# A change to a kernel

A Trainium2 kernel in raw Bass. Each change is traced through the code before it is run; then its result is given, and at the end why.

## The inputs

From the reference program:

~~~python
D_MODEL = 1024
BATCH = 1
SEQ = 512
DEPTH = 1
N_META = 16
EPS = 1e-6
ROPE_THETA = 10000.0
GLA_HEADS = 4
GLA_DK = 64
GLA_DV = 128
GLA_LOWRANK = 16
GLA_GATE_NORM = 16.0
GLA_CHUNK = 64
DSA_HEADS = 8
DSA_HD = 64
IDX_HEADS = 8
IDX_HD = 64
TOPK_MAX = 256
Q_BLOCK = 128
D_FF = 2816
GLA_WIDTH = GLA_HEADS * GLA_DV
DSA_WIDTH = DSA_HEADS * DSA_HD
MIX_WIDTH = GLA_WIDTH + DSA_WIDTH
IN_SIZES = (GLA_HEADS * GLA_DK, GLA_HEADS * GLA_DK, GLA_WIDTH, GLA_WIDTH, GLA_LOWRANK,
            DSA_WIDTH, DSA_WIDTH, DSA_WIDTH, IDX_HEADS * IDX_HD, IDX_HD, IDX_HEADS)
IN_COLS = sum(IN_SIZES)
kernel_name = "hymba_gla_dsa_macaron"
_drawn_inputs = setup_inputs
def setup_inputs(seed: int = 0) -> dict:
    key = jax.random.key(seed)
    ks = jax.random.split(key, 20)
    f32 = jnp.float32
    def w(k, shape, fan_in):
        return jax.random.normal(k, shape, f32) * (fan_in ** -0.5)
    def gain(k, shape):
        return 1.0 + 0.02 * jax.random.normal(k, shape, f32)
    return {
        "x": jax.random.normal(ks[0], (BATCH, SEQ, D_MODEL), f32),
        "meta_tokens": jax.random.normal(ks[1], (N_META, D_MODEL), f32),
        "ffn1_norm": gain(ks[2], (DEPTH, D_MODEL)),
        "ffn1_w_gate": w(ks[3], (DEPTH, D_MODEL, D_FF), D_MODEL),
        "ffn1_w_up": w(ks[4], (DEPTH, D_MODEL, D_FF), D_MODEL),
        "ffn1_w_down": w(ks[5], (DEPTH, D_FF, D_MODEL), D_FF),
        "mix_norm": gain(ks[6], (DEPTH, D_MODEL)),
        "w_in": w(ks[7], (DEPTH, D_MODEL, IN_COLS), D_MODEL),
        "gla_w_a2": w(ks[8], (DEPTH, GLA_LOWRANK, GLA_HEADS * GLA_DK), GLA_LOWRANK),
        "gla_b_a": 0.01 * jax.random.normal(ks[9], (DEPTH, GLA_HEADS * GLA_DK), f32),
        "gla_head_norm": gain(ks[10], (DEPTH, GLA_DV)),
        "w_out": w(ks[11], (DEPTH, MIX_WIDTH, D_MODEL), MIX_WIDTH),
        "ffn2_norm": gain(ks[12], (DEPTH, D_MODEL)),
        "ffn2_w_gate": w(ks[13], (DEPTH, D_MODEL, D_FF), D_MODEL),
        "ffn2_w_up": w(ks[14], (DEPTH, D_MODEL, D_FF), D_MODEL),
        "ffn2_w_down": w(ks[15], (DEPTH, D_FF, D_MODEL), D_FF),
        "final_norm": gain(ks[16], (D_MODEL,)),
    }
def setup_inputs(seed=0):
    import zlib
    import numpy as np
    out = dict(_drawn_inputs(seed))
    spreads = {}
    factors = {'ffn1_norm': 4.279,
     'mix_norm': 2.689,
     'gla_b_a': 8.0,
     'gla_head_norm': 6.431,
     'ffn2_norm': 7.825,
     'final_norm': 2.857}
    for name, (base, spread) in spreads.items():
        noise = np.random.default_rng([zlib.crc32(name.encode()), seed]).standard_normal(out[name].shape)
        drawn = base * np.exp(spread * noise) if base else spread * noise
        out[name] = __import__('jax').numpy.asarray(drawn.astype(out[name].dtype))
    for name, factor in factors.items():
        out[name] = (out[name] * factor).astype(out[name].dtype)
    return out
~~~

## The kernel

This version passes the check below. Parts that the changes do not touch are left out, as marked.

~~~python
import math
from contextlib import ExitStack
import concourse.bass as bass
from concourse import mybir
F32 = mybir.dt.float32
F32R = mybir.dt.float32r
U8 = mybir.dt.uint8
ALU = mybir.AluOpType
ACT = mybir.ActivationFunctionType
AX_X = mybir.AxisListType.X
P = 128
D = 1024
KT = D // P
META, SEQ = 16, 512
TOK = META + SEQ
HALF = TOK // 2
D_FF = 2816
FT = D_FF // P
EPS = 1e-6
GLA_HEADS, DK, DV = 4, 64, 128
HD = 64
HEADS = 8
TOPK = min(256, SEQ // 4)
GATE_NORM = 16.0
RING = 4
# ... lines 26 to 30 left out
FFN_UNITS = 2 * FT + KT * len(GROUPS)
C_GQK, C_GV, C_GR, C_GA, C_DQK, C_DV, C_IQ, C_IK = 0, 512, 1024, 1536, 1552, 2576, 3088, 3600
N_GA, N_IKW, G_COL = 16, HD + HEADS, 96
M_IQ, M_IKW, M_GV, M_DQK, M_DV, M_GQK, M_GR, MIX_UNITS = 0, 4, 5, 9, 17, 21, 25, 29
N_DQK = 8
U_FFN1 = 0
U_MIX = U_FFN1 + FFN_UNITS
U_OUT = U_MIX + MIX_UNITS
U_FFN2 = U_OUT + KT
U_END = U_FFN2 + FFN_UNITS
BLK = [(0, TOPK)] + [(TOPK + 100 * i, 100) for i in range((TOK - TOPK) // 100)]
SEEN = [s + n for s, n in BLK]
MASK_AT = [sum(SEEN[:b]) for b in range(len(BLK))]
WIN = [(w, min(P, TOK - w)) for w in range(0, TOK, P)]
FULL_WIN = TOK // P
LEVELS = [1, 2, 4, 8, 16, 32, 64]
NLV = len(LEVELS) + 1
# ... lines 48 to 55 stand in the diff
    return ap.rearrange("p (a n) -> p a n", a=2)
def tokens_of(norm):
# ... lines 58 to 62 left out
def build(nc, x, meta, ffn1, ffn2, mix_norm, w_in, w_a2, b_a, head_norm, w_out, final_norm,
          cos_t, sin_t, out):
    ctx = ExitStack()
    with ctx:
        def sb(name, shape, dt=F32, scope=ctx):
            return scope.enter_context(nc.sbuf_tensor(name, shape, dt))
        def sem(name):
            return ctx.enter_context(nc.semaphore(name))
        ps = ctx.enter_context(nc.psum_tensor("ps", [P, 8, 512], F32))
        h = sb("h", [P, KT, TOK])
        xh = sb("xh", [P, KT, TOK], F32R)
        xl = sb("xl", [P, KT, TOK], F32R)
# ... lines 75 to 77 left out
        rstd = sb("rstd", [P, TOK])
# ... lines 79 to 81 left out
        ident = sb("ident", [P, P])
        ones = sb("ones", [P, P])
# ... lines 84 to 88 left out
        scrap = sb("scrap", [P, 1])
        n_orow = len(WIN) * GLA_HEADS
        pick = sb("pick", [P, 2 * n_orow - 1])
# ... lines 92 to 96 left out
        pja = sb("pja", [P, 8, TOK])
        iq = sb("iq", [P, 4, TOK])
        sw = sb("sw", [P, 4, TOK])
        pjb = sb("pjb", [P, 8, TOK])
        dv = sb("dv", [P, 5, HEADS * (HD + 1)])
        mask = sb("mask", [P, sum(SEEN)])
# ... lines 103 to 105 left out
        ik, ga = ikga[:, 0, :], ikga[:, 1, :]
        gb = sb("gb", [P, 2, TOK])
        tri = sb("tri", [P, P])
        lvm = sb("lvm", [P, len(LEVELS), P], U8)
        S = t1[:, 0:GLA_HEADS * DV].rearrange("p (g n) -> p g n", g=GLA_HEADS)
# ... lines 111 to 113 left out
        orow = t0[0:len(WIN) * GLA_HEADS, 0:P]
        rout = small[:, 76:80]
        top8 = [small[:, 96:104], small[:, 104:112]]
        elast = small[:, 56:66]
# ... lines 118 to 123 left out
        xa = sb("xa", [P, 2, TOK], F32, gla_scope)
        xb = sb("xb", [P, 2, TOK], F32, gla_scope)
# ... lines 126 to 134 left out
        gq, gk = pja[:, 4:6, :], pja[:, 6:8, :]
        gr = [cs[:, :, :], pjb[:, 6:8, :]]
# ... lines 137 to 145 left out
        w_split = sem("w_split")
        w_used = sem("w_used")
# ... lines 148 to 154 left out
        norm_sum, var_done, inv_done, rstd_done = sem("norm_sum"), sem("var_done"), sem("inv_done"), sem("rstd_done")
# ... lines 156 to 158 left out
        tables_done, pj_kept = sem("tables_done"), sem("pj_kept")
        iw_scaled, ga_scaled = sem("iw_scaled"), sem("ga_scaled")
# ... lines 161 to 164 left out
        v_kept_dve = sem("v_kept_dve")
        tok_turned, tok_kept, v_kept = sem("tok_turned"), sem("tok_kept"), sem("v_kept")
        idx_done, relu_done, acc_done = sem("idx_done"), sem("relu_done"), sem("acc_done")
        top_found, top_taken, mask_done = sem("top_found"), sem("top_taken"), sem("mask_done")
        q_sin, q_cos, q_roped = sem("q_sin"), sem("q_cos"), sem("q_roped")
        z_done, gate_neg, gate_abs, gate_exp, gate_ln, gate_g, gate_cum = (
# ... lines 171 to 178 stand in the diff
            sem("o_sq"), sem("o_sum"), sem("o_var"), sem("o_inv"), sem("o_rstd"), sem("gr_kept"),
            sem("gr_silu"), sem("o_spread"), sem("m_hi"), sem("m_lo"))
# ... lines 181 to 184 left out
        kd_ready, qe_ready, kd_diff, kd_exp, qe_exp, el_exp, s_zero = (
            sem("kd_ready"), sem("qe_ready"), sem("kd_diff"), sem("kd_exp"), sem("qe_exp"), sem("el_exp"),
# ... lines 187 to 189 left out
        at_act, h_early, out_even, sq2_done = sem("at_act"), sem("h_early"), sem("out_even"), sem("sq2_done")
# ... lines 191 to 197 left out
        scrap_done = sem("scrap_done")
# ... lines 199 to 213 left out
        def keep_y(eng, half):
            eng.wait_ge(rstd_done, 4)
            for t in range(4):
                eng.wait_ge(y_turned, 4 * half + t + 1)
                src, dst = ps[:, 4 * half + t, :], xin[:, t, 512 * half:512 * half + 512]
# ... lines 219 to 222 left out
        def swap_r(sp, swap, n):
            sp.wait_ge(pj_kept, 5 + n + 1)
# ... lines 225 to 227 left out
                sp.wait_ge(q_roped, n - 3)
# ... lines 229 to 234 stand in the diff
            n = TOK if TOK % (2 * LEVELS[g - 1]) == 0 else FULL_WIN * P
# ... lines 236 to 241 left out
        STEPS = [(g, ws) for g in range(NLV) for ws in lv_steps(g)]
        def steps_before(g):
            return sum(len(lv_steps(k)) for k in range(g))
        AT_DVE = steps_before(NLV - 2)
# ... lines 246 to 253 stand in the diff
                    pe.wait_ge(var_done, 2)
                if m >= 4:
                    pe.wait_ge(pj_kept, m - 3)
                rows = G_COL + N_GA if m == M_IKW else P
                product(U_MIX + m, 2 * (m % 4), rows, xh, xl, KT,
# ... lines 259 to 265 stand in the diff
                for b, (s, n) in enumerate(blocks):
                    if m0 == M_DV and q == 0 and b in (0, 4):
                        pe.wait_ge(pj_kept, 5 + (6 if b == 0 else 7))
                    for k in range(2):
                        for c, (xx, ww) in enumerate(((xh, wh), (xl, wh), (xh, wl))):
# ... lines 271 to 276 stand in the diff
                d, slot, tile = 2 * pair + dd, H_OUT_U[n] % RING, (k0 + k + 4) % KT
                early = n < 2
                bank = EARLY_BANK[d] if early else OUT_BANK[d]
# ... lines 280 to 284 left out
            def out_step(n, k):
                u = H_OUT_U[n]
                if k == 0:
                    pe.wait_ge(w_split, u + RING + 1)
                for dd in range(2):
                    for c in range(3):
                        mm = out_mm(n, k, dd, c)
                    if n >= 4 and k == 3 and dd == 0:
                        mm.then_inc(out_even, 1)
                if k == 3:
                    mm.then_inc(w_used, 1)
            def out_tiles(n):
# ... lines 297 to 302 left out
                        mm.then_inc(out_even, 1)
# ... lines 304 to 336 stand in the diff
                    for part in range(2):
# ... lines 338 to 363 stand in the diff
                if k == 0:
                    pe.wait_ge(w_split, u + RING + 1)
                    if m == 0:
                        pe.wait_ge(v_kept, 4)
                    else:
                        fill_kept(pe, m - 1)
                mm = product_k(u % RING, 0, P, xh, xl, k, KT, k, 1)
                if k == KT - 1:
                    mm.then_inc(w_used, 1)
# ... lines 373 to 400 left out
            def turn_out(i, t):
# ... lines 402 to 404 left out
                for j in range(4):
                    mm = pe.transpose(ps[:, 4 + t % 2, j * w:(j + 1) * w], onat[0:w, j * P:(j + 1) * P],
# ... lines 407 to 414 stand in the diff
                        values(N_ATT - 1)
                    turn_out(n, t)
                    continue
                if n + 1 < N_ATT:
                    pe.wait_ge(lg_done, n + 1 if n + 1 <= HEADS else n)
                    logits(n + 1)
                if n == 0:
                    pe.wait_ge(v_kept, 7)
# ... lines 423 to 436 stand in the diff
                        mm = product_k(u % RING, bank, P, xh, xl, k, KT, k, 1)
                    if g % 2 == 1:
                        mm.then_inc(w_used, 1)
# ... lines 440 to 451 stand in the diff
                    pe.wait_ge(lv_x, 3 * g)
                for ws in lv_steps(g):
                    if n >= AT_DVE + 3:
                        pe.wait_ge(at_act, n - 2 - AT_DVE)
                    elif n >= 3:
                        pe.wait_ge(at_done, max(n - 2, 5) if n >= 5 else n - 2)
                    for w in ws:
                        s, width = WIN[w]
# ... lines 460 to 465 left out
                        else:
                            for t in range(2):
                                c = 2 * P * (w - ws[0]) + t * width
                                mm = pe.matmul(ps[0:width, lv_bank(n), c:c + width], xbuf[g % 2][:, t, s:s + width],
                                               zq[g % 2][:, t, :, s // 2:(s + width) // 2], start=True, stop=True)
# ... lines 471 to 493 stand in the diff
            pe.wait_ge(picked, 2)
# ... lines 495 to 512 stand in the diff
                for hd in range(GLA_HEADS):
                    t, e = hd // 2, 64 * (hd % 2)
                    o = ps[:, 1 + w % 2, hd * width:(hd + 1) * width]
# ... lines 516 to 527 stand in the diff
                for w, (s, width) in enumerate(WIN):
                    c, skip = GLA_HEADS * w + hd, max(META - s, 0)
                    mm = pe.matmul(ps[:, 1 + hd, s + skip - META:s + width - META],
# ... lines 531 to 537 stand in the diff
                    pe.wait_ge(o_normed, GLA_HEADS)
# ... lines 539 to 548 left out
        def key_view(ap, b):
            return ap if SEEN[b] <= 512 else halves(ap)
        def key_psum(b, w, bank):
            return ps[0:w, bank, 0:SEEN[b]] if SEEN[b] <= 512 else ps[0:w, bank:bank + 2, 0:HALF]
# ... lines 553 to 558 left out
        def qk_bank(n):
            return 6 if n < HEADS else 6 + n % 2
        TURNS = []
        for n_head in range(N_ATT):
            TURNS.append((True, n_head))
# ... lines 564 to 575 stand in the diff
            eng.wait_ge(pt_dve if by_dve(n) else pt_act, n // 2 + 1)
        def turn_free(eng, t):
# ... lines 578 to 595 left out
        def act_mixer(act, hi, prep_hi, root):
# ... lines 597 to 624 left out
            for q in range(1, 4):
                hi(U_MIX + M_GV + q + 2)
            keep_v(gv[:, :, :], M_GV, WIN, RC_WIN, 2)
            for n, (b, hd) in enumerate(INDEX):
                w = BLK[b][1]
# ... lines 630 to 636 stand in the diff
            act.wait_ge(nba_done, 1)
            for t in range(2):
                act.wait_ge(z_done, t + 1)
                z = ps[:, 4 + 2 * t:6 + 2 * t, 0:HALF]
                act.activation(halves(t01[:, t, :]), z, ACT.Relu, scale=-1.0, bias=nba[:, t:t + 1]).then_inc(gate_neg, 1)
# ... lines 642 to 644 left out
            for r in range(N_DQK):
# ... lines 646 to 648 left out
                if r == 1:
                    act.wait_ge(gate_abs, 2)
                    act.activation(gb[:, :, :], gb[:, :, :], ACT.Exp, scale=-1.0).then_inc(gate_exp, 1)
                if r == 2:
                    act.wait_ge(gate_exp, 1)
                    act.activation(gb[:, :, :], gb[:, :, :], ACT.Ln, bias=1.0).then_inc(gate_ln, 1)
            for q in range(4):
# ... lines 656 to 663 stand in the diff
                b, hd, s, w = att_step(n)
                row = lg[0:w, n % 4, 0:SEEN[b]]
                act.wait_ge(lg_done, n + 1)
                act.activation(row, row, ACT.Exp, scale=-1.0, bias=stat[0:w, n % 4:n % 4 + 1]).then_inc(exp_done, 1)
            probs(0)
            for is_head, n in TURNS:
                if is_head:
                    if n + 1 < N_ATT:
# ... lines 672 to 679 stand in the diff
                    act.wait_ge(n_turned, n + 1)
                    act.activation(ah[:, 0:4, s:s + w], ps[:, 4 + t % 2, 0:4 * w].rearrange(
                        "p (j n) -> p j n", j=4), ACT.Copy).then_inc(m_hi, 1)
            def level_exp(g):
                act.wait_ge(lv_diff, 2 * g)
                part = xbuf[g % 2][:, :, 0:TOK if TOK % (2 * LEVELS[g - 1]) == 0 else FULL_WIN * P]
                act.activation(part, part, ACT.Exp, scale=-1.0 / GATE_NORM).then_inc(lv_exp, 1)
            def level_take(g):
                b = LEVELS[g - 1]
                for k, ws in enumerate(lv_steps(g)):
                    n = steps_before(g) + k
                    g4, c = GLA_HEADS * len(ws), ws[0] * GLA_HEADS * P
                    act.wait_ge(lv_mm, n + 1)
                    for m in range(P // (2 * b)):
                        rows = slice(2 * b * m, 2 * b * m + b)
                        src = ps[rows, lv_bank(n), 0:g4 * P // 2].rearrange("p (g m b) -> p g m b", g=g4, b=b)
# ... lines 696 to 731 stand in the diff
            for hd in range(GLA_HEADS):
                act.wait_ge(o_normed, hd + 1)
                act.activation(ah[:, 4 + hd, META:TOK], oT[:, hd, META:TOK], ACT.Copy).then_inc(g_hi, 1)
            hi(U_OUT + 7)
# ... lines 736 to 742 left out
        def dve_mixer(dve, prep, prep_lo):
# ... lines 744 to 845 left out
            def scale_out(i):
# ... lines 847 to 849 left out
                dve.wait_ge(pv_done, HEADS * (i + 1))
# ... lines 851 to 853 left out
                dve.wait_ge(sum_inv, i + 1)
# ... lines 855 to 867 stand in the diff
                    dve.wait_ge(gate_neg, 2)
                    dve.tensor_tensor(t01[:, :, :], t01[:, :, :], gb[:, :, :], ALU.add).then_inc(gate_g, 1)
                elif 2 <= n < 2 + 2 * len(WIN):
                    t, (s, w) = (n - 2) // len(WIN), WIN[(n - 2) % len(WIN)]
                    dve.wait_ge(gate_g, 1)
                    dve.tensor_tensor_scan(gb[:, t, s:s + w], ones[:, 0:w], t01[:, t, s:s + w], 0.0, ALU.mult,
                                           ALU.add).then_inc(gate_cum, 1)
                elif 12 <= n < 16:
# ... lines 876 to 886 stand in the diff
                    if n % HEADS == 0 and n:
                        scale_out(n // HEADS - 1)
                    if by_dve(n):
                        keep_probs(dve, n)
                else:
                    if n == len(BLK) - 1:
                        scale_out(n)
                    s, w = BLK[ATT_ORDER[n]]
                    t = TURNS.index((False, n))
# ... lines 896 to 905 stand in the diff
                b5, x5 = lv_ap(gb, g), lv_ap(xbuf[g % 2], g)
                s = LEVELS[g - 1]
                ref = b5[:, :, :, 0, s - 1:s].broadcast_to([P, 2, b5.shape[2], s])
                dve.tensor_tensor(x5[:, :, :, 0, :], ref, b5[:, :, :, 0, :], ALU.subtract).then_inc(lv_diff, 1)
# ... lines 910 to 919 left out
            def level_take(g):
                for k, ws in enumerate(lv_steps(g)):
                    n = steps_before(g) + k
                    w, width = ws[0], WIN[ws[0]][1]
                    dve.wait_ge(lv_mm, n + 1)
                    bank = lv_bank(n)
                    if g == 0:
                        src = ps[0:width, bank:bank + 2, 0:2 * width].rearrange("p e (t n) -> p t e n", t=2)
                        sel = ident[0:width, 0:width].unsqueeze(1).unsqueeze(1).broadcast_to([width, 2, 2, width])
                        dve.tensor_tensor(at_win(w), src, sel, ALU.mult).then_inc(at_done, 1)
                    else:
                        b, g4 = LEVELS[g - 1], GLA_HEADS * len(ws)
                        dve.wait_ge(at_done, n)
                        src = ps[0:width, bank, 0:g4 * width // 2].rearrange("p (g m b) -> p g m b", g=g4, b=b)
                        sel = lvm[0:width, g - 1, 0:width].rearrange("p (m a b) -> p m a b", a=2, b=b)[:, :, 1, :]
                        sel = sel.unsqueeze(1).broadcast_to([width, g4, width // (2 * b), b])
                        c = w * GLA_HEADS * P
# ... lines 937 to 968 stand in the diff
                dve.wait_ge(w_used, U_OUT + (d - 4) // 2 + RING + 1)
                part = h[:, d, META:TOK]
                dve.tensor_tensor(part, ps[:, EARLY_BANK[d], :], part, ALU.add).then_inc(h_early, 1)
            dve.wait_ge(gr_silu, 2)
            for w, (s, n) in enumerate(WIN):
                if w < FULL_WIN:
                    dve.wait_ge(s_mm, w + 1)
                    if w:
                        dve.wait_ge(s_new, GLA_HEADS * w)
# ... lines 978 to 984 stand in the diff
                            dve.scalar_tensor_tensor(out=old, in0=old,
                                                     scalar=elast[e:e + DK, 5 * t + w:5 * t + w + 1], in1=new,
                                                     op0=ALU.mult, op1=ALU.add).then_inc(s_new, 1)
# ... lines 988 to 992 left out
                for pair in range(2):
# ... lines 994 to 1006 stand in the diff
                dve.wait_ge(o_spread, hd + 1)
                dve.tensor_tensor(o, ps[:, 1 + hd, :], o, ALU.mult).then_inc(o_normed, 1)
# ... lines 1009 to 1143 left out
        def _(pool):
# ... lines 1145 to 1201 left out
            for n in range(8):
# ... lines 1203 to 1206 left out
                pool.tensor_tensor(pjb[:, n, :], pjb[:, n, :], cosr, ALU.mult).then_inc(q_cos, 1)
                pool.wait_ge(q_sin, n + 1)
                pool.wait_ge(q_cos, n + 1)
                pool.tensor_tensor(pjb[:, n, :], pjb[:, n, :], s, ALU.add).then_inc(q_roped, 1)
# ... lines 1211 to 1218 stand in the diff
                lo(U_MIX + M_GR + m)
            lo(U_OUT)
            lo(U_OUT + 1)
            run(U_OUT + 2, U_END - U_OUT - 2)
        @block.scalar
        def _(act):
            def hi(u, i=None):
                slot = u % RING
                if u == U_MIX + M_IKW:
                    act.wait_ge(ikw_loaded, 16)
                if i is None and u >= U_END:
                    return
                act.wait_ge(w_in_slot[slot], at(i, 16, 16 * (u // RING + 1)))
                act.wait_ge(w_used, at(i, RING, u + 1))
                act.activation(wh[:, slot, :], raw[:, slot, :], ACT.Copy).then_inc(w_hi, 1)
# ... lines 1234 to 1406 left out
            def product(u, bank, m, rh, rl, kts, i=None, before_k=None, tiles=range(KT), norm=1):
                slot = u % RING
                pe.wait_ge(w_split, at(i, RING, u + RING + 1))
                for k in range(kts):
                    if before_k:
                        before_k(k)
                    mm = product_k(slot, bank, m, rh, rl, k, kts, tiles[k], norm)
                mm.then_inc(w_used, 1)
            def product_k(slot, bank, m, rh, rl, k, kts, tile, norm):
                for n, (w, r) in enumerate(((wh, rh), (wh, rl), (wl, rh))):
                    for a, t, width in parts_of(norm):
                        mm = pe.matmul(ps[0:m, bank + a, 0:width], w[:, slot, k * P:k * P + m],
                                       r[:, tile, t:t + width], start=(k == 0 and n == 0),
                                       stop=(k == kts - 1 and n == 2))
                return mm
# ... lines 1422 to 1531 left out
~~~

## The check

Each version is built for the chip and then run in the instruction-level simulator with its race detector on. The run must end, and the outputs must be finite and agree with the reference within bounds. A version can fail by a data race, a semaphore race, a deadlock, NaN or inf, wrong values, a read of memory that it has not written, or a refusal by the build. The simulator fills memory that was never written with NaN and refuses most reads of bytes that still belong to an earlier tile. The race detector takes semaphore waits and drains, with what follows from them, as order. Queue order serves between TensorE's matmuls and transposes, except in the row-tile case below; on another engine it does not order a compute instruction's write after an earlier compute instruction's read, whatever the distance. It also counts as data races, when nothing orders them, two engines on one PSUM bank and 32-partition quadrant, reads included; two matmuls from different row tiles of one tiling mode into one bank and quadrant; and two Pool instructions in which different Q7 cores both read or both write the same 16 partitions, the cores being counted from each operand's start partition. A wait on an engine's compute instruction covers its earlier compute instructions. Most reads of SBUF or PSUM bytes last written under another tensor's name are refused, padding included.

## Change 1, to the kernel above

~~~diff
--- before.py
+++ after.py
@@ -48,8 +48,8 @@
 RC_WIN = [0, 1, 2, 3, 9]
 RC_BLK = [4, 5, 6, 7, 8]
 OUT_HALVES = [(4, 2), (4, 3), (4, 0), (4, 1), (0, 0), (0, 1), (0, 2), (0, 3)]
-OUT_BANK = [5, 6, 7, 0, 1, 2, 3, 4]
-EARLY_BANK = {4: 5, 5: 6, 6: 7, 7: 0}
+OUT_BANK = [7, 0, 5, 6, 1, 2, 3, 4]
+EARLY_BANK = {4: 7, 5: 0, 6: 5, 7: 6}
 def at(i, step, base):
     return base if i is None else i * step + base
 def halves(ap):
@@ -171,8 +171,8 @@
             sem("z_done"), sem("gate_neg"), sem("gate_abs"), sem("gate_exp"), sem("gate_ln"), sem("gate_g"),
             sem("gate_cum"))
         zq_zero, picked = sem("zq_zero"), sem("picked")
-        gqk_pool, gqk_scaled, lv_diff, lv_exp, lv_x, lv_mm, at_done = (
-            sem("gqk_pool"), sem("gqk_scaled"), sem("lv_diff"), sem("lv_exp"), sem("lv_x"), sem("lv_mm"), sem("at_done"))
+        gqk_scaled, lv_diff, lv_exp, lv_x, lv_mm, at_done = (
+            sem("gqk_scaled"), sem("lv_diff"), sem("lv_exp"), sem("lv_x"), sem("lv_mm"), sem("at_done"))
         kd_turned, kd_kept, s_mm, s_new, o_mm = (
             sem("kd_turned"), sem("kd_kept"), sem("s_mm"), sem("s_new"), sem("o_mm"))
         o_sq, o_sum, o_var, o_inv, o_rstd, gr_kept, gr_silu, o_spread, m_hi, m_lo = (
@@ -229,6 +229,8 @@
             swap(5 + n, pjb[:, n, :], sw[:, n % 4, :])
         V_BANKS = {M_GV: [4, 5, 6, 7, 2], M_DV: [0, 1, 2, 3, 4]}
         INDEX = [(b0 + c, hd) for b0 in (1, 3) for hd in range(HEADS) for c in range(2)]
+        def index_pair(n):
+            return (2, 3, 1)[n % 3]
         relu_buf = [gb[:, 0, :], gb[:, 1, :], xb[:, 1, :]]
         RC = [(RC_WIN[w], s, n) for w, (s, n) in enumerate(WIN)] + [(RC_BLK[b], s, n) for b, (s, n) in enumerate(BLK)]
         def lv_ap(ap, g):
@@ -246,8 +248,10 @@
         zq = [t01[:, :, :].rearrange("p t (e n) -> p t e n", e=2),
               ikga[:, :, :].rearrange("p t (e n) -> p t e n", e=2)]
         xbuf = [xa, xb]
-        kdt = gk.rearrange("p t n -> p (t n)")[:, 0:FULL_WIN * 2 * P].rearrange(
+        kdt = pjb[:, 4:6, :].rearrange("p t n -> p (t n)")[:, 0:FULL_WIN * 2 * P].rearrange(
             "p (w t n) -> p w t n", w=FULL_WIN, t=2)
+        kdx = mask[:, MASK_AT[-1] + SEEN[-1] - 2 * FULL_WIN * P:].rearrange("p (t n) -> p t n", t=2)
+        qe = sw[:, 0:2, :]
         def pe_mixer(pe, product, product_k, norm_product):
             for m in range(5):
                 if m == 3:
@@ -259,7 +263,7 @@
                         before_k=(lambda k: pe.wait_ge(x_lo, KT + k + 1)) if m == 0 else None)
                 if m == 0:
                     norm_product(1)
-            def v_unit(m0, q, blocks):
+            def v_unit(m0, q, blocks, between=None):
                 u = U_MIX + m0 + q
                 slot = u % RING
                 pe.wait_ge(w_split, u + RING + 1)
@@ -271,6 +275,8 @@
                             mm = pe.matmul(ps[0:n, V_BANKS[m0][b], :], xx[:, 2 * q + k, s:s + n],
                                            ww[:, slot, k * 512:(k + 1) * 512], start=(q == 0 and k == 0 and c == 0),
                                            stop=(q == 3 and k == 1 and c == 2))
+                            if between:
+                                between(6 * b + 3 * k + c)
                 mm.then_inc(w_used, 1)
             def out_mm(n, k, dd, c):
                 k0, pair = OUT_HALVES[n]
@@ -304,33 +310,49 @@
                 mm.then_inc(w_used, 1)
             pe.wait_ge(pj_kept, 4)
             v_unit(M_GV, 0, WIN)
-            pe.wait_ge(pj_kept, 5)
-            pe.wait_ge(iw_scaled, 1)
-            pe.wait_ge(ga_scaled, 1)
-            pe.wait_ge(rstd_done, 2)
-            for c, s, n in RC:
-                pe.matmul(ps[0:n, 3, c:c + 1], rstd[0:1, s:s + n], ones[0:1, 0:1], start=True, stop=True)
-            for b in range(1, len(BLK)):
-                s, n = BLK[b]
-                mm = pe.transpose(ps[0:n, 1, 8 * b:8 * b + 8], ga[64:64 + HEADS, s:s + n],
-                                  ident[64:64 + HEADS, 64:64 + HEADS])
-            mm.then_inc(tok_turned, 1)
-            for q in range(1, 4):
+            def turn_columns(n):
+                if n == 0:
+                    pe.wait_ge(pj_kept, 5)
+                    pe.wait_ge(iw_scaled, 1)
+                    pe.wait_ge(ga_scaled, 1)
+                    pe.wait_ge(rstd_done, 2)
+                if n < len(RC):
+                    c, s, w = RC[n]
+                    pe.matmul(ps[0:w, 3, c:c + 1], rstd[0:1, s:s + w], ones[0:1, 0:1], start=True, stop=True)
+                elif n < len(RC) + len(BLK) - 1:
+                    b = n - len(RC) + 1
+                    s, w = BLK[b]
+                    mm = pe.transpose(ps[0:w, 1, 8 * b:8 * b + 8], ga[64:64 + HEADS, s:s + w],
+                                      ident[64:64 + HEADS, 64:64 + HEADS])
+                    if b == len(BLK) - 1:
+                        mm.then_inc(tok_turned, 1)
+            v_unit(M_GV, 1, WIN, turn_columns)
+            for q in range(2, 4):
                 v_unit(M_GV, q, WIN)
             pe.wait_ge(iq_his, 8)
             pe.wait_ge(iqs_stacked, 8 * 16)
             pe.wait_ge(iks_stacked, 2 * 16)
+            def dqk_step(k):
+                u = U_MIX + M_DQK
+                if k == 0:
+                    pe.wait_ge(w_split, u + RING + 1)
+                    pe.wait_ge(tok_kept, 4)
+                mm = product_k(u % RING, 0, P, xh, xl, k, KT, k, 1)
+                if k == KT - 1:
+                    mm.then_inc(w_used, 1)
             for n, (b, hd) in enumerate(INDEX):
-                q = (n + 2) % 4
-                if n == 2:
+                q = index_pair(n)
+                if n == 0:
+                    pe.wait_ge(v_kept, 1)
+                elif n == 1:
+                    pe.wait_ge(v_kept_dve, 1)
+                elif n == 2:
+                    pe.wait_ge(v_kept_dve, 3)
                     pe.wait_ge(tok_kept, 4)
-                elif n < 2:
-                    pe.wait_ge([v_kept, v_kept_dve][n], 1)
-                elif n == 3:
-                    pe.wait_ge(v_kept, 2)
-                    pe.wait_ge(v_kept_dve, 3)
                 else:
-                    pe.wait_ge(relu_done, n - 3)
+                    if n == 3:
+                        pe.wait_ge(v_kept, 2)
+                    pe.wait_ge(relu_done, n - 2)
                 s, w = BLK[b]
                 for a, (k0, kn) in enumerate(key_parts(b)):
                     kn = max(kn, 256)
@@ -338,26 +360,26 @@
                         mm = pe.matmul(ps[0:w, 2 * q + a, 0:kn], iqs[:, hd, s:s + w], iks[:, part, k0:k0 + kn],
                                        start=(part == 0), stop=(part == 1))
                 mm.then_inc(idx_done, 1)
+                if n % 4 == 3:
+                    dqk_step(n // 4)
             for t in range(2):
                 q = 2 + t
-                pe.wait_ge(relu_done, 29 + t)
+                pe.wait_ge(relu_done, 31 + t)
                 for a in range(2):
                     mm = pe.matmul(ps[:, 2 * q + a, 0:HALF], wa2[:, t, :], ga[0:N_GA, a * HALF:(a + 1) * HALF],
                                    start=True, stop=True)
                 mm.then_inc(z_done, 1)
-            with pe.Fori(0, N_DQK // 4) as i:
-                for j in range(4):
-                    if j >= 2:
-                        pe.wait_ge(gate_abs, j - 1)
-                        pe.wait_ge(gate_neg, j - 1)
-                    else:
-                        pe.wait_ge(relu_done, 32)
-                    pe.wait_ge(pj_kept, at(i, 4, j + 2))
-                    product(U_MIX + M_DQK + j, 2 * j, P, xh, xl, KT, i)
+            for r in range(1, N_DQK):
+                if r == 1:
+                    pe.wait_ge(relu_done, 30)
+                elif r < 4:
+                    pe.wait_ge(gate_abs, r - 1)
+                    pe.wait_ge(gate_neg, r - 1)
+                else:
+                    pe.wait_ge(pj_kept, 5 + r - 3)
+                product(U_MIX + M_DQK + r, 2 * (r % 4), P, xh, xl, KT)
             for q in range(4):
                 v_unit(M_DV, q, BLK)
-            pe.wait_ge(pj_kept, 5 + N_DQK)
-            product(U_MIX + M_GQK, 5, P, xh, xl, KT)
             def fill_step(n):
                 m, k = divmod(n, KT)
                 u = U_MIX + FILL_UNITS[m]
@@ -407,8 +429,10 @@
                                       ident[0:w, 0:w])
                 mm.then_inc(n_turned, 1)
             pe.wait_ge(q_roped, 8)
-            pe.wait_ge(pj_kept, 5 + N_DQK + 1)
+            pe.wait_ge(pj_kept, 5 + N_DQK)
             logits(0)
+            for k in range(KT):
+                fill_step(k)
             for t, (is_head, n) in enumerate(TURNS):
                 if not is_head:
                     if n == len(BLK) - 1:
@@ -423,14 +447,25 @@
                     pe.wait_ge(dv_ones, 1)
                 else:
                     values(n - 1)
-                fill_step(n)
+                fill_step(KT + n)
                 turn_probs(n, t)
+            def turn_kd(c):
+                if c == 0:
+                    pe.wait_ge(gr_kept, 3)
+                    pe.wait_ge(kd_ready, 2)
+                else:
+                    pe.wait_ge(kd_kept, 1)
+                for w in (2 * c, 2 * c + 1):
+                    for t in range(2):
+                        mm = pe.transpose(ps[:, 1, (2 * (w % 2) + t) * P:(2 * (w % 2) + t + 1) * P],
+                                          kdx[:, t, w * P:(w + 1) * P], ident[:, :])
+                mm.then_inc(kd_turned, 1)
             n = 0
             for g in range(NLV):
                 if g < 4:
                     u, bank = U_MIX + M_GR + 2 + g // 2, 5 * (g // 2)
                     if g == 0:
-                        fill_kept(pe, 4)
+                        fill_kept(pe, 5)
                     if g % 2 == 0:
                         pe.wait_ge(w_split, u + RING + 1)
                     for k in range(4 * (g % 2), 4 * (g % 2) + 4):
@@ -440,12 +475,11 @@
                 else:
                     if g == 4:
                         pe.wait_ge(m_lo, len(BLK))
-                        pe.wait_ge(gr_kept, 4)
-                    for k in range(2 * (g % 2), 2 * (g % 2) + 2):
-                        out_step((g - 4) // 2, k)
+                    out_step(0, g - 4)
+                if g in (2, 3):
+                    turn_kd(g - 2)
                 if g == 0:
-                    pe.wait_ge(gqk_pool, 1)
-                    pe.wait_ge(gqk_scaled, 3)
+                    pe.wait_ge(gqk_scaled, 4)
                     pe.wait_ge(zq_zero, 4)
                     pe.wait_ge(m_lo, len(BLK))
                 else:
@@ -471,23 +505,15 @@
                     mm.then_inc(lv_mm, 1)
                     n += 1
             pe.wait_ge(at_done, AT_DVE)
-            pe.wait_ge(at_act, len(STEPS) - AT_DVE)
-            pe.wait_ge(kd_ready, 2)
-            for w, (s, width) in enumerate(WIN[0:FULL_WIN]):
-                for t in range(2):
-                    c = (2 * (w % 2) + t) * P
-                    mm = pe.transpose(ps[:, 1 + w // 2, c:c + P], xb[:, t, s:s + width], ident[:, :])
-                if w % 2:
-                    mm.then_inc(kd_turned, 1)
+            pe.wait_ge(kd_kept, 2)
             pe.wait_ge(qe_ready, 1)
-            pe.wait_ge(kd_kept, 2)
             def square_sums(windows):
                 for w in windows:
                     s, width = WIN[w]
                     pe.wait_ge(o_sq, 2 * (w + 1))
                     for hd in range(GLA_HEADS):
                         c = GLA_HEADS * w + hd
-                        mm = pe.matmul(ps[0:n_orow, 4, 0:width], pick[:, n_orow - 1 - c:2 * n_orow - 1 - c],
+                        mm = pe.matmul(ps[0:n_orow, 3, 0:width], pick[:, n_orow - 1 - c:2 * n_orow - 1 - c],
                                        o_square[hd // 2][:, hd % 2, s:s + width], start=(c == 0),
                                        stop=(c == n_orow - 1))
                 return mm
@@ -495,18 +521,22 @@
             for w, (s, width) in enumerate(WIN):
                 if w:
                     if w == 1:
-                        pe.wait_ge(h_early, 2)
-                    out_step(2, w - 1)
+                        pe.wait_ge(gr_kept, 4)
+                    out_step(1, w - 1)
                 if w == 4:
                     square_sums([0, 1, 2])
                 if w:
                     pe.wait_ge(s_new, GLA_HEADS * w)
+                else:
+                    pe.wait_ge(at_act, 2)
                 if w < FULL_WIN:
                     for hd in range(GLA_HEADS):
                         t, e = hd // 2, 64 * (hd % 2)
-                        mm = pe.matmul(ps[e:e + DK, 3, t * DV:(t + 1) * DV], kdt[0:width, w, t, e:e + DK],
+                        mm = pe.matmul(ps[e:e + DK, 4, t * DV:(t + 1) * DV], kdt[0:width, w, t, e:e + DK],
                                        gv[0:width, w, hd * DV:(hd + 1) * DV], start=True, stop=True)
                     mm.then_inc(s_mm, 1)
+                if w == 0:
+                    pe.wait_ge(at_act, len(STEPS) - AT_DVE)
                 if w >= 2:
                     pe.wait_ge(o_sq, 2 * (w - 1))
                     pe.wait_ge(o_gated, 2 * (w - 1))
@@ -516,12 +546,13 @@
                     mm = pe.matmul(o, gv[0:width, w, hd * DV:(hd + 1) * DV], at_win(w)[:, t, hd % 2, :], start=True,
                                    stop=(w == 0))
                     if w:
-                        mm = pe.matmul(o, S[:, hd, :], xa[:, t, s:s + width], start=False, stop=True)
+                        mm = pe.matmul(o, S[:, hd, :], qe[:, t, s:s + width], start=False, stop=True)
                 mm.then_inc(o_mm, 1)
+            pe.wait_ge(h_early, 2)
+            out_step(2, 0)
             square_sums([3, 4]).then_inc(o_sum, 1)
-            pe.wait_ge(h_early, 4)
-            out_step(3, 0)
-            out_step(3, 1)
+            for k in range(1, 4):
+                out_step(2, k)
             pe.wait_ge(o_gated, 2 * len(WIN))
             pe.wait_ge(o_rstd, 1)
             for hd in range(GLA_HEADS):
@@ -531,7 +562,10 @@
                                    ident[0:n_orow, c:c + 1].broadcast_to([n_orow, P]), orow[:, skip:width],
                                    start=True, stop=True)
                 mm.then_inc(o_spread, 1)
-            out_step(3, 2)
+                if hd:
+                    if hd == 1:
+                        pe.wait_ge(h_early, 4)
+                    out_step(3, hd - 1)
             out_step(3, 3)
             for n in range(4, 8):
                 if n == 6:
@@ -564,12 +598,12 @@
             if n_head % HEADS == 3 and n_head > HEADS:
                 TURNS.append((False, n_head // HEADS - 1))
         TURNS.append((False, len(BLK) - 1))
-        FILL_UNITS = [M_GQK + 1, M_GQK + 2, M_GQK + 3, M_GR, M_GR + 1]
+        FILL_UNITS = [M_GQK, M_GQK + 1, M_GQK + 2, M_GQK + 3, M_GR, M_GR + 1]
         def fill_kept(eng, m):
-            if m < 3:
+            if m < 4:
                 eng.wait_ge(gqk_scaled, m + 1)
             else:
-                eng.wait_ge(gr_kept, m - 2)
+                eng.wait_ge(gr_kept, m - 3)
         def by_dve(n):
             return n % 2 == 0
         def probs_kept(eng, n):
@@ -630,7 +664,7 @@
                 act.wait_ge(idx_done, n + 1)
                 if n >= 3:
                     act.wait_ge(acc_done, n - 2)
-                act.activation(key_view(relu_buf[n % 3][0:w, 0:SEEN[b]], b), key_psum(b, w, 2 * ((n + 2) % 4)),
+                act.activation(key_view(relu_buf[n % 3][0:w, 0:SEEN[b]], b), key_psum(b, w, 2 * index_pair(n)),
                                ACT.Relu).then_inc(relu_done, 1)
             u = U_MIX + M_DQK
             act.wait_ge(acc_done, 32)
@@ -656,8 +690,6 @@
                 hi(U_MIX + M_DV + q + 2)
             keep_v(dv_heads, M_DV, BLK, RC_BLK, 5)
             hi(U_MIX + M_GQK + 2)
-            act.wait_ge(w_used, U_MIX + M_GQK + RING + 1)
-            act.activation(halves(gq[:, 0, :]), ps[:, 5:7, 0:HALF], ACT.Copy, scale=DK ** -0.5).then_inc(pj_kept, 1)
             hi(U_MIX + M_GQK + 3)
             act.activation(scrap[:, :], scrap[:, :], ACT.Exp).then_inc(scrap_done, 1)
             def probs(n):
@@ -672,8 +704,11 @@
                         probs(n + 1)
                     if not by_dve(n):
                         keep_probs(act, n)
-                    if n % KT == 0 and n:
-                        hi(U_MIX + M_GR + n // KT - 1)
+                    if n % KT == 1:
+                        hi(U_MIX + M_GR + n // KT)
+                    if n == 26:
+                        act.wait_ge(kd_diff, 2)
+                        act.activation(kdx, kdx, ACT.Exp, scale=-1.0 / GATE_NORM).then_inc(kd_exp, 1)
                 else:
                     s, w = BLK[ATT_ORDER[n]]
                     t = TURNS.index((False, n))
@@ -696,36 +731,36 @@
                         dst = AT[rows, c:c + g4 * P].rearrange("p (g m a b) -> p g m a b", g=g4, a=2, b=b)
                         last = act.activation(dst[:, :, m, 1, :], src[:, :, m, :], ACT.Copy)
                     last.then_inc(at_act, 1)
-            level_exp(1)
-            hi(U_OUT)
-            hi(U_OUT + 1)
-            for g in range(2, NLV):
+            def kd_keep(c):
+                act.wait_ge(kd_turned, c + 1)
+                act.activation(kdt[:, 2 * c:2 * c + 2, :, :], ps[:, 1, :].rearrange(
+                    "p (w t n) -> p w t n", w=2, t=2), ACT.Copy).then_inc(kd_kept, 1)
+            for g in range(1, NLV):
                 level_exp(g)
-                if g in (3, 5):
-                    hi(U_OUT + 2 + (g - 3) // 2)
-            act.wait_ge(at_done, AT_DVE)
-            level_take(NLV - 2)
-            act.wait_ge(lv_mm, steps_before(NLV - 1))
-            act.activation(xa[:, :, :], gb[:, :, :], ACT.Exp, scale=-1.0 / GATE_NORM).then_inc(qe_exp, 1)
-            act.activation(elast.rearrange("p (t w) -> p t w", t=2)[:, :, 0:FULL_WIN],
-                           gb[:, :, P - 1:FULL_WIN * P:P], ACT.Exp, scale=-1.0 / GATE_NORM).then_inc(el_exp, 1)
-            level_take(NLV - 1)
-            act.wait_ge(kd_diff, 2)
-            act.activation(xb[:, :, 0:FULL_WIN * P], xb[:, :, 0:FULL_WIN * P], ACT.Exp,
-                           scale=-1.0 / GATE_NORM).then_inc(kd_exp, 1)
+                if g in (1, 2, 4):
+                    hi(U_OUT + 1 + g // 2)
+                if g in (3, 4):
+                    kd_keep(g - 3)
+                if g == 5:
+                    act.activation(qe, gb[:, :, :], ACT.Exp, scale=-1.0 / GATE_NORM).then_inc(qe_exp, 1)
+                    act.activation(elast.rearrange("p (t w) -> p t w", t=2)[:, :, 0:FULL_WIN],
+                                   gb[:, :, P - 1:FULL_WIN * P:P], ACT.Exp, scale=-1.0 / GATE_NORM).then_inc(el_exp, 1)
             act.wait_ge(gr_kept, 4)
             for part in gr:
                 act.activation(part, part, ACT.Silu).then_inc(gr_silu, 1)
+            act.wait_ge(at_done, AT_DVE)
+            level_take(NLV - 2)
+            level_take(NLV - 1)
+            act.activation(scrap[:, :], scrap[:, :], ACT.Sqrt).then_inc(scrap_done, 1)
             for w, (s, n) in enumerate(WIN):
                 act.wait_ge(o_mm, w + 1)
-                if w == 0:
-                    act.wait_ge(kd_turned, 2)
                 o = ps[:, 1 + w % 2, 0:GLA_HEADS * n].rearrange("p (g n) -> p g n", g=GLA_HEADS)
                 for pair in range(2):
                     act.activation(o_square[pair][:, :, s:s + n], o[:, 2 * pair:2 * pair + 2, :],
                                    ACT.Square).then_inc(o_sq, 1)
-                if w < 2:
-                    hi(U_OUT + 4 + w)
+                if w == 1:
+                    hi(U_OUT + 4)
+            hi(U_OUT + 5)
             act.wait_ge(o_inv, 1)
             act.activation(orow, orow, ACT.Sqrt).then_inc(o_rstd, 1)
             hi(U_OUT + 6)
@@ -855,13 +890,13 @@
                 dve.tensor_tensor(onat[0:w, :].rearrange("p (a h d) -> p a h d", a=2, d=HD), o[:, :, :, 0:HD],
                                   r.unsqueeze(3).broadcast_to([w, 2, 4, HD]), ALU.mult).then_inc(o_scaled, 1)
             def keep_fill(m):
-                unit = M_GQK + 1 + m
-                bank = 5 if m == 6 else 0
-                dst = pja[:, 5 + m, :] if m < 3 else gr[(m - 3) // 2][:, (m - 3) % 2, :]
+                unit = M_GQK + m
+                bank = 5 if m == 7 else 0
+                dst = pja[:, 4 + m, :] if m < 4 else gr[(m - 4) // 2][:, m % 2, :]
                 dve.wait_ge(w_used, U_MIX + unit + RING + 1)
                 dve.scalar_tensor_tensor(out=halves(dst), in0=ps[:, bank:bank + 2, 0:HALF],
-                                         scalar=DK ** -0.5 if m == 0 else 1.0, in1=halves(rstd[:, :]), op0=ALU.mult,
-                                         op1=ALU.mult).then_inc(gqk_scaled if m < 3 else gr_kept, 1)
+                                         scalar=DK ** -0.5 if m < 2 else 1.0, in1=halves(rstd[:, :]), op0=ALU.mult,
+                                         op1=ALU.mult).then_inc(gqk_scaled if m < 4 else gr_kept, 1)
             def gate_work(n):
                 if n == 1:
                     dve.wait_ge(gate_ln, 1)
@@ -876,11 +911,23 @@
                     e, z = n % 2, zq[(n - 12) // 2]
                     dve.wait_ge(gate_cum, 2 * len(WIN))
                     dve.memset(z[64 * (1 - e):64 * (1 - e) + DK, :, e, :], 0.0).then_inc(zq_zero, 1)
+                elif n == 25:
+                    for t in range(2):
+                        b3 = gb[:, t, 0:FULL_WIN * P].rearrange("p (w n) -> p w n", n=P)
+                        x3 = kdx[:, t, :].rearrange("p (w n) -> p w n", n=P)
+                        dve.tensor_tensor(x3, b3[:, :, P - 1:P].broadcast_to([P, FULL_WIN, P]), b3,
+                                          ALU.subtract).then_inc(kd_diff, 1)
+                elif n == 28:
+                    dve.wait_ge(kd_exp, 1)
+                    dve.wait_ge(gqk_scaled, 4)
+                    for t in range(2):
+                        dve.tensor_tensor(kdx[:, t, :], kdx[:, t, :], gk[:, t, 0:FULL_WIN * P],
+                                          ALU.mult).then_inc(kd_ready, 1)
             masked(0)
             for is_head, n in TURNS:
                 if is_head:
-                    if n % KT == 0 and n:
-                        keep_fill(n // KT - 1)
+                    if n % KT == 0:
+                        keep_fill(n // KT)
                     if n + 1 < N_ATT:
                         masked(n + 1)
                     gate_work(n)
@@ -896,10 +943,9 @@
                     dve.wait_ge(m_hi, n + 1)
                     dve.tensor_tensor(al[:, 0:4, s:s + w], ps[:, 4 + t % 2, 0:4 * w].rearrange(
                         "p (j n) -> p j n", j=4), ah[:, 0:4, s:s + w].bitcast(F32), ALU.subtract).then_inc(m_lo, 1)
-            keep_fill(4)
+            keep_fill(5)
             dve.wait_ge(gate_cum, 2 * len(WIN))
-            dve.wait_ge(gqk_pool, 1)
-            dve.wait_ge(gqk_scaled, 3)
+            dve.wait_ge(gqk_scaled, 4)
             def level_diff(g):
                 if g >= 3:
                     dve.wait_ge(lv_mm, steps_before(g - 1))
@@ -937,32 +983,20 @@
                         dst = AT[0:width, c:c + g4 * width].rearrange("p (g m a b) -> p g m a b", g=g4, a=2, b=b)
                         dve.copy_predicated(dst[:, :, :, 1, :], sel, src).then_inc(at_done, 1)
             level_diff(1)
+            level_take(0)
             for g in range(1, NLV):
                 level_x(g)
                 if g + 1 < NLV:
                     level_diff(g + 1)
-                if g - 1 < NLV - 2:
+                if 0 < g - 1 < NLV - 2:
                     level_take(g - 1)
-                if g in (2, 4):
-                    keep_fill(4 + g // 2)
-            dve.wait_ge(lv_mm, len(STEPS))
-            for t in range(2):
-                b3 = gb[:, t, 0:FULL_WIN * P].rearrange("p (w n) -> p w n", n=P)
-                x3 = xb[:, t, 0:FULL_WIN * P].rearrange("p (w n) -> p w n", n=P)
-                dve.tensor_tensor(x3, b3[:, :, P - 1:P].broadcast_to([P, FULL_WIN, P]), b3,
-                                  ALU.subtract).then_inc(kd_diff, 1)
-            dve.wait_ge(qe_exp, 1)
-            dve.tensor_tensor(xa[:, :, :], xa[:, :, :], gq, ALU.mult).then_inc(qe_ready, 1)
-            dve.wait_ge(kd_exp, 1)
-            for t in range(2):
-                dve.tensor_tensor(xb[:, t, 0:FULL_WIN * P], xb[:, t, 0:FULL_WIN * P], gk[:, t, 0:FULL_WIN * P],
-                                  ALU.mult).then_inc(kd_ready, 1)
+                if g in (1, 3):
+                    keep_fill(6 + g // 2)
+                if g == 5:
+                    dve.wait_ge(qe_exp, 1)
+                    dve.tensor_tensor(qe, qe, gq, ALU.mult).then_inc(qe_ready, 1)
+            dve.wait_ge(lv_mm, steps_before(NLV - 1))
             dve.memset(S[:, :, :], 0.0).then_inc(s_zero, 1)
-            dve.wait_ge(kd_ready, 2)
-            for c in range(2):
-                dve.wait_ge(kd_turned, c + 1)
-                dve.tensor_copy(kdt[:, 2 * c:2 * c + 2, :, :], ps[:, 1 + c, :].rearrange(
-                    "p (w t n) -> p w t n", w=2, t=2)).then_inc(kd_kept, 1)
             dve.wait_ge(s_zero, 1)
             dve.wait_ge(el_exp, 1)
             def add_early(d):
@@ -978,7 +1012,7 @@
                         dve.wait_ge(o_mm, w + 1)
                     for hd in range(GLA_HEADS):
                         t, e = hd // 2, 64 * (hd % 2)
-                        new, old = ps[e:e + DK, 3, t * DV:(t + 1) * DV], S[e:e + DK, hd, :]
+                        new, old = ps[e:e + DK, 4, t * DV:(t + 1) * DV], S[e:e + DK, hd, :]
                         if w == 0:
                             dve.tensor_copy(old, new).then_inc(s_new, 1)
                         else:
@@ -994,13 +1028,12 @@
                     dve.scalar_tensor_tensor(out=oT[:, 2 * pair:2 * pair + 2, s:s + n], in0=o[:, 2 * pair:2 * pair + 2, :],
                                              scalar=hn, in1=gr[pair][:, :, s:s + n], op0=ALU.mult,
                                              op1=ALU.mult).then_inc(o_gated, 1)
-                if w == 3:
-                    add_early(6)
-                    add_early(7)
             dve.wait_ge(o_sum, 1)
-            dve.tensor_scalar(orow, ps[0:n_orow, 4, 0:P], 1.0 / DV, EPS, ALU.mult, ALU.add).then_inc(o_var, 1)
+            dve.tensor_scalar(orow, ps[0:n_orow, 3, 0:P], 1.0 / DV, EPS, ALU.mult, ALU.add).then_inc(o_var, 1)
             dve.wait_ge(o_var, 1)
             dve.reciprocal(orow, orow).then_inc(o_inv, 1)
+            add_early(6)
+            add_early(7)
             dve.wait_ge(o_gated, 2 * len(WIN))
             def norm_out(hd):
                 o = oT[:, hd, META:TOK]
@@ -1211,8 +1244,6 @@
             lo(U_MIX + M_DV + 3)
             lo(U_MIX + M_GQK)
             lo(U_MIX + M_GQK + 1)
-            pool.wait_ge(pj_kept, 5 + N_DQK + 1)
-            pool.tensor_tensor(gq[:, 0, :], gq[:, 0, :], rstd[:, :], ALU.mult).then_inc(gqk_pool, 1)
             lo(U_MIX + M_GQK + 2)
             lo(U_MIX + M_GQK + 3)
             for m in range(4):
~~~

### Trace

1. Hunks in order.
 - `OUT_BANK`/`EARLY_BANK`: banks 7,0,5,6 permuted.
 - `gqk_pool` removed.
 - `index_pair` is (2,3,1).
 - `kdt` moves to `pjb[:, 4:6]`; new views `kdx` (end of `mask`) and `qe` (`sw[:, 0:2]`).
 - PE: `between` in `v_unit`, and `turn_columns` (banks 3, 1).
 - PE: `dqk_step` inside the index loop (bank 0); z waits; unrolled DQK; GQK product dropped.
 - PE: one extra fill before the turns; `turn_kd` in bank 1 at g 2 and 3; `out_step` moves; S update to bank 4, square sums to bank 3.
 - `FILL_UNITS` has six entries.
 - ACT: `hi` schedule, kd exp at n=26, `kd_keep`, qe at g=5, Silu earlier, scrap Sqrt.
 - DVE: `keep_fill` renumbered, gate_work 25 and 28, `level_take(0)` earlier, qe at g=5, S memset earlier, `add_early(6/7)` later.
 - Pool: the `gqk_pool` step is removed.

2. `turn_columns`: does the callback cover its 14 cases? `6 * b + 3 * k + c` runs 0..29. `RC` has 10 entries and `BLK` 5, so n=0..9 write bank 3 and n=10..13 transpose b=1..4 into bank 1; b=4 increments `tok_turned`. The open groups of `v_unit(M_GV, 1)` lie in banks 4,5,6,7,2. By the Trainium skill's PSUM page a start flag clears its own bank only, so the partial sums survive. `pj_kept` 5, `iw_scaled` 1 and `ga_scaled` 1 come first, so bank 1 is free. `w_split` of M_GV+1 is now waited before `tok_turned`; the preparation lines for that unit are left out.

3. Index loop. Banks are 2*`index_pair`: n=0 bank 4, n=1 bank 6, n=2 bank 2, n=3 bank 4. Blocks 1..3 see 228, 328 and 428 keys, one bank each; block 4 sees 528, two banks, first at n=17. Reuse distance is 3: n waits `relu_done, n - 2`, which is relu n-3. Is GV's bank 2 (window 4) kept before n=2? ACT keeps two windows and DVE three; the passing waits for banks 4 and 6 give ACT windows 0,1 and DVE 2,3,4, so `v_kept_dve` 3 covers it. `tok_kept` 4 covers bank 3, and `v_kept` 2 at n=3 covers bank 5. ACT reads `2 * index_pair(n)`, the same pair.

4. `dqk_step` runs at n=3,7,...,31, k=0..7, in banks 0,1, which no index pair uses. `pj_kept` 5 and `tok_kept` 4 clear them. It needs `w_split` for M_DQK. ACT issues `hi(U_MIX + M_GV + q + 2)` at q=2, unit 9, before its index loop, and that needs only unit 5 used. The matching low-part preparation is in left-out lines, so a cycle there can be neither shown nor excluded.

5. z and DQK. n=30 uses pair 2, n=31 pair 3, n=29 pair 1. z t=0 (banks 4,5) waits relu 31 and t=1 waits 32. r=1 (banks 2,3) waits 30. r=2,3 wait the gate reads of z. r=4 waits `pj_kept` 6, r=7 waits 9: the same as the old `at(i, 4, j + 2)`. The total is now 13; `logits(0)` waits 13, and `swap_r` at n=7 asks 13.

6. Fill. PE runs steps 0..7 before the turns (bank 0 after `v_kept` 4, DV blocks 0 and 1), then KT+n up to 47, m=5. At n=0, step 8 waits `gqk_scaled` 1. DVE does `masked(0)`, whose logits precede the fill, then `keep_fill(0)`. No cycle. m=4 goes to `gr[0][:,0]`, m=5 to `[:,1]`, m=6,7 to `gr[1]`, with bank 5 for m=7 matching `5 * (g // 2)`. Units 21,22 get the DK scale. ACT `hi` at n=1 is unit 25, needing unit 21 (complete); n=9 needs 22 (PE n=7); n=33 is unit 29, needing 25 (PE n=31).

7. `kdx` is `mask[:, 616:1640]`. `MASK_AT` is 0,128,356,684,1112. Are those masks still wanted at n=25? `ATT_ORDER` is left out, but `qk_bank` gives the first 8 heads bank 6 alone, which the two-bank block 4 needs. A descending order leaves blocks 1 and 0, columns 0..355, for n>=24. DVE's write after its own mask reads needs a wait: `masked(23)` feeds `lg_done`, ACT's exp, the PE turn, and DVE's `keep_probs(24)`. That chain orders it. `gate_cum` was waited at n=12. ACT waits `kd_diff` 2; DVE at 28 waits `kd_exp` and `gqk_scaled` 4, made at n=24. ACT reaches 26 without needing DVE's 28.

8. Levels, as machine order. Step counts are 5,3,3,3,3,2,2,2: `AT_DVE` is 19, the total 23. DVE g=1 does `keep_fill(6)` after PE g=1's product, which needs only g=0 done, and `level_take(0)` supplies `at_done`. PE g=2 `turn_kd(0)` waits `gr_kept` 3, from that keep. ACT g=3 keeps it; `level_exp(3)` needs diff 3, which needs `lv_mm` 8 (PE g<=1). PE g=3 waits `kd_kept` 1, already reachable. `level_diff(4)` needs `lv_mm` 11; PE n=10 needs `at_done` 8, from `level_take(1)`. `keep_fill(7)` at g=3 needs PE's g=3 product, which comes before the wait for `kd_kept` 1. No cycle. `hi(U_OUT+2)` at g=2 needs unit 27 (PE g=1), `hi(U_OUT+3)` at g=4 needs unit 28 (PE g=3).

9. qe: ACT writes it at g=5 after `level_exp(5)`. DVE waits `qe_exp` with diff 5 long given. PE waits `qe_ready`. The memset of `S` in `t1` waits `lv_mm` 21, so even levels, which use `zq[0]`, are finished; g=7 uses `ikga`. Whether `AT`, `oT` or `o_square` lie in `sw` or `pjb[:, 4:6]` stands in left-out lines.

10. PSUM at the end. Bank 4 gets S after `at_act` 2. With three single level banks 2,3,4 in turn (`2 + n % 3`, definition left out), n=20 is bank 4's last and is ACT's second take. Step 22 is bank 3; `at_act` 4 precedes bank 2's o and bank 3's sums. Bank 1 is freed by `kd_kept` 2. `out_step(0)` at g 4..7 uses 7 and 0; bank 0 is free since `gr_kept` 3, bank 7 since `at_done` 5. `out_step(1)` uses 5,6 after `gr_kept` 4. `out_step(2)` reuses 7,0 after `h_early` 2; `out_step(3)` reuses 5,6 after `h_early` 4. `o_spread` in bank 3 follows `o_rstd`, in bank 4 follows `s_new` 16.

11. Is there a cycle in the tail? DVE gives `o_inv`, then waits `w_used` of U_OUT+1, ended by `out_step(1, 3)` at w=4. ACT's `hi(U_OUT+5)` needs the same unit. `hi(U_OUT+6)` needs `out_step(2, 3)`, which PE reaches without ACT's Sqrt. `hi(U_OUT+7)` needs `out_step(3, 3)`, after `h_early` 4. All close. The new scrap Sqrt takes a positive value left by Exp; waits on `scrap_done`, if any, are left out.

12. No printed line shows a fault. The riskiest access is `kdx` over live masks, closed by the turn chain into `keep_probs(24)`; next is bank 4 after `at_act` 2. Remaining doubt sits in hidden aliases and in unit 9's preparation. The forecast is a pass.

Verdict before the run: it passes the check (chance of passing: 79 in 100).

### Result

The version passed the check. It also gave the right result on a Trainium2 chip.

## Why change 1 passed

A near version failed with a data race:

~~~text
PsumBankConflict: PSUM bank conflict (core 0): Activation READ(ps) and the earlier PE WRITE(ps) both use PSUM bank 3, partitions 0-31, and nothing orders them: the earlier instruction is PE instruction #4986 and engine Activation is only synchronized with PE instructions through #4983.
Prior Instruction I-7449 :  PE Matmult out=[dt.float32@ps_set+1664:[[4096, 64], [1, 128]]] in=[dt.float32@gv_set+256:[[2560, 128], [1, 128]], dt.float32@pjb_set+2240:[[4224, 128], [1, 64]]] start_tensor_calc=True stop_tensor_calc=True tile_size=(128, 64) tile_position=(0, 0) 
[cut]
~~~

From that version to this one:

~~~diff
--- before.py
+++ after.py
@@ -514,5 +514,5 @@
                     for hd in range(GLA_HEADS):
                         c = GLA_HEADS * w + hd
-                        mm = pe.matmul(ps[0:n_orow, 4, 0:width], pick[:, n_orow - 1 - c:2 * n_orow - 1 - c],
+                        mm = pe.matmul(ps[0:n_orow, 3, 0:width], pick[:, n_orow - 1 - c:2 * n_orow - 1 - c],
                                        o_square[hd // 2][:, hd % 2, s:s + width], start=(c == 0),
                                        stop=(c == n_orow - 1))
@@ -533,5 +533,5 @@
                     for hd in range(GLA_HEADS):
                         t, e = hd // 2, 64 * (hd % 2)
-                        mm = pe.matmul(ps[e:e + DK, 3, t * DV:(t + 1) * DV], kdt[0:width, w, t, e:e + DK],
+                        mm = pe.matmul(ps[e:e + DK, 4, t * DV:(t + 1) * DV], kdt[0:width, w, t, e:e + DK],
                                        gv[0:width, w, hd * DV:(hd + 1) * DV], start=True, stop=True)
                     mm.then_inc(s_mm, 1)
@@ -1013,5 +1013,5 @@
                     for hd in range(GLA_HEADS):
                         t, e = hd // 2, 64 * (hd % 2)
-                        new, old = ps[e:e + DK, 3, t * DV:(t + 1) * DV], S[e:e + DK, hd, :]
+                        new, old = ps[e:e + DK, 4, t * DV:(t + 1) * DV], S[e:e + DK, hd, :]
                         if w == 0:
                             dve.tensor_copy(old, new).then_inc(s_new, 1)
@@ -1030,5 +1030,5 @@
                                              op1=ALU.mult).then_inc(o_gated, 1)
             dve.wait_ge(o_sum, 1)
-            dve.tensor_scalar(orow, ps[0:n_orow, 4, 0:P], 1.0 / DV, EPS, ALU.mult, ALU.add).then_inc(o_var, 1)
+            dve.tensor_scalar(orow, ps[0:n_orow, 3, 0:P], 1.0 / DV, EPS, ALU.mult, ALU.add).then_inc(o_var, 1)
             dve.wait_ge(o_var, 1)
             dve.reciprocal(orow, orow).then_inc(o_inv, 1)
~~~

The tightest place is window 0. PE writes the first S products after only `pe.wait_ge(at_act, 2)`, while ACT's `level_take(NLV - 1)` may still be reading its last level results. `at_act` counts steps 19 to 22, so a value of 2 covers only steps 19 and 20. The full wait, `pe.wait_ge(at_act, len(STEPS) - AT_DVE)` (4), comes after these products. The products are therefore safe only in a bank that steps 21 and 22 do not use. `ps[e:e + DK, 4, t * DV:(t + 1) * DV]` provides that. The square sums, now in bank 3, come after the full wait.

The near version had the two banks exchanged. Its message names a PE write at `ps_set+1664`, which is 3*512 + 128: bank 3, t=1. The operands `gv_set+256` and `pjb_set+2240` (2112 + 128) give hd=2, w=0. The ACT read in the same bank is likely step 22's take, since the message names no source line.

The deciding rule is that two engines may not use one PSUM bank and quadrant without order, reads included. It comes from the check and the message, and the Trainium skill's PSUM page reports the same collision as a hardware error. The near version on a chip: not run.

The trace in hindsight. The forecast was right. Step 10 decided it: `at_act` 2 clears bank 4, and bank 3 needs the later wait for 4. The near message agrees with its "step 22 is bank 3". Recounting steps 19 to 22 by its guessed `2 + n % 3` gives banks 3, 4, 2, 3.

Step 12 ranked `kdx` over the masks first and bank 4 second; the near run shows how close the second was. Step 7 rests on an inferred `ATT_ORDER`, step 10 on the unseen `lv_bank`, and step 11 on the unseen `H_OUT_U` and on the value in `scrap`. Steps 2, 4 and 9 leave preparation order and aliases open. The pass settles these for the simulator, and the right chip result agrees.

To carry over. When a product is moved ahead of the full wait on another engine's PSUM reads, list which steps the smaller semaphore value covers. Check that the product's bank is absent from the steps still being read.
